# A change to a kernel

A Trainium2 kernel in raw Bass. Each change is traced through the code before it is run; then its result is given, and at the end why.

## The inputs

From the reference program:

~~~python
D_MODEL = 1024
BATCH = 1
SEQ = 512
DEPTH = 1
DEC_BATCH = 1
DEC_SEQ = 32
PAST_LEN = 256
CHUNK = 64
EPS = 1e-6
NEG = -1e30
N_HEADS_A = 16
N_KV_A = 4
GROUP_A = N_HEADS_A // N_KV_A
HEAD_DIM_A = D_MODEL // N_HEADS_A
WINDOW = 128
WIN_CHUNKS = WINDOW // CHUNK
BAND = (WIN_CHUNKS + 1) * CHUNK
N_HEADS_B = 4
DV_B = D_MODEL // N_HEADS_B
DK_B = DV_B // 2
GATE_RANK = 16
GATE_TAU = 16.0
GLA_BLOCK = 16
D_FF = (((8 * D_MODEL + 2) // 3 + 255) // 256) * 256
WA_Q = N_HEADS_A * HEAD_DIM_A
WA_KV = N_KV_A * HEAD_DIM_A
WB_K = N_HEADS_B * DK_B
WB_V = N_HEADS_B * DV_B
SPLIT_SIZES = (WA_Q, WA_KV, WA_KV, WB_K, WB_K, WB_V, WB_V, GATE_RANK, D_MODEL, D_MODEL)
SPLIT_POINTS = tuple(int(v) for v in np.cumsum(SPLIT_SIZES)[:-1])
P_IN = int(sum(SPLIT_SIZES))
kernel_name = "hybrid_swa_sink_gla_stream_step"
_drawn_inputs = setup_inputs
def setup_inputs(seed: int = 0) -> dict:
    key = jax.random.key(seed)
    ks = jax.random.split(key, 20)
    nrm = lambda k, shape, s: jax.random.normal(k, shape, jnp.float32) * s
    L = min(WINDOW, PAST_LEN)
    return {
        "x_prompt": nrm(ks[0], (BATCH, SEQ, D_MODEL), 1.0),
        "x_sample": nrm(ks[1], (DEC_BATCH, DEC_SEQ, D_MODEL), 1.0),
        "cache_swa_k": nrm(ks[2], (DEPTH, DEC_BATCH, L, N_KV_A, HEAD_DIM_A), 1.0),
        "cache_swa_v": nrm(ks[3], (DEPTH, DEC_BATCH, L, N_KV_A, HEAD_DIM_A), 1.0),
        "state_gla": nrm(ks[4], (DEPTH, DEC_BATCH, N_HEADS_B, DK_B, DV_B), 0.5),
        "w_in": nrm(ks[5], (DEPTH, D_MODEL, P_IN), D_MODEL ** -0.5),
        "w_a2": nrm(ks[6], (DEPTH, GATE_RANK, WB_K), GATE_RANK ** -0.5),
        "b_a": nrm(ks[7], (DEPTH, WB_K), 0.1),
        "g_q": 1.0 + nrm(ks[8], (DEPTH, HEAD_DIM_A), 0.02),
        "g_k": 1.0 + nrm(ks[9], (DEPTH, HEAD_DIM_A), 0.02),
        "sinks": nrm(ks[10], (DEPTH, N_HEADS_A), 0.5),
        "g_ob": 1.0 + nrm(ks[11], (DEPTH, DV_B), 0.02),
        "w_out": nrm(ks[12], (DEPTH, D_MODEL, D_MODEL), D_MODEL ** -0.5),
        "g_mix": 1.0 + nrm(ks[13], (DEPTH, D_MODEL), 0.02),
        "g_ffn": 1.0 + nrm(ks[14], (DEPTH, D_MODEL), 0.02),
        "w_gate": nrm(ks[15], (DEPTH, D_MODEL, D_FF), D_MODEL ** -0.5),
        "w_up": nrm(ks[16], (DEPTH, D_MODEL, D_FF), D_MODEL ** -0.5),
        "w_down": nrm(ks[17], (DEPTH, D_FF, D_MODEL), D_FF ** -0.5),
    }
def setup_inputs(seed=0):
    import zlib
    import numpy as np
    out = dict(_drawn_inputs(seed))
    spreads = {}
    factors = {'g_q': 40.533, 'sinks': 200.0, 'g_ob': 8.0, 'g_ffn': 4.048}
    for name, (base, spread) in spreads.items():
        noise = np.random.default_rng([zlib.crc32(name.encode()), seed]).standard_normal(out[name].shape)
        drawn = base * np.exp(spread * noise) if base else spread * noise
        out[name] = __import__('jax').numpy.asarray(drawn.astype(out[name].dtype))
    for name, factor in factors.items():
        out[name] = (out[name] * factor).astype(out[name].dtype)
    return out
~~~

## The kernel

This version passes the check below. Parts that the changes do not touch are left out, as marked.

~~~python
from contextlib import ExitStack
import numpy as np
import concourse.bass as bass
from concourse import mybir
F32 = mybir.dt.float32
F32R = mybir.dt.float32r
I32 = mybir.dt.int32
ALU = mybir.AluOpType
ACT = mybir.ActivationFunctionType
P = 128
D = 1024
SEQ = 512
DEC = 32
T = SEQ + DEC
TH = T // 2
KC = D // P
EPS = 1e-6
NEG = -1e30
HEADS_A, KV_A, HD = 16, 4, 64
CHUNK, WINDOW = 64, 128
HEADS_B, DK, DV = 4, 128, 256
RANK = 16
TAU = 16.0
FF = 2816
O_QA, O_KA, O_VA = 0, 1024, 1280
O_QB, O_KB, O_VB, O_RB = 1536, 2048, 2560, 3584
# ... lines 27 to 32 stand in the diff
SJ = NJ - 1
ROWS_ACT, ROWS_DVE = (0, 2, 4), (1, 3)
SCALE_ACT, SCALE_DVE = (0, 2), (1, 3, 4)
def input_tiles():
    tiles = [("a1", 0, [(O_A1, P)])]
    for h in range(HEADS_B):
        tiles += [("kB", h, [(O_KB + h * DK, P)]), ("qB", h, [(O_QB + h * DK, P)])]
        tiles += [("vB", 2 * h + f, [(O_VB + h * DV + f * P, P)]) for f in range(2)]
    tiles += [("kA", i, [(O_KA + i * P, P)]) for i in range(2)]
    tiles += [("vA", i, [(O_VA + i * P, P)]) for i in range(2)]
    tiles += [("qA", 4 * u + i, [(O_QA + (8 * u + i) * HD, HD), (O_QA + (8 * u + 4 + i) * HD, HD)])
              for u in range(2) for i in range(4)]
# ... lines 45 to 48 left out
IN_TILES = input_tiles()
N_IN = len(IN_TILES)
TILE_OF = {(kind, i): n for n, (kind, i, _) in enumerate(IN_TILES)}
OUT0 = N_IN
FF_GROUPS = [8, 8, 6]
GU0, DN0 = [], []
_n = OUT0 + KC
for _m in FF_GROUPS:
    GU0.append(_n)
    DN0.append(_n + 2 * _m)
    _n += 2 * _m + KC
N_TILES = _n
N_SMALL = 7
USES = [2 if kind in ("vB", "vA", "kA", "qA") else 1 for kind, _, _ in IN_TILES]
USES += [1] * (N_TILES - N_IN)
POST_TILES = [n for n in range(N_IN) if USES[n] == 2]
def uses_before(n):
    return sum(USES[m] for m in range(n % 2, n, 2))
UNITS = [(g, j, par) for g in range(KV_A) for j in range(NJ) for par in range(2)]
NU = len(UNITS)
NB = 4
LAG_T, LAG_V = 3, 4
UNIT0 = TILE_OF["ga", 1]
EARLY = 3
KEYS_OUT = TILE_OF["qA", 2]
BIAS0 = TILE_OF["qA", 1]
def gla_tile(h, step):
    return 7 + 4 * h + (0, 1, 1, 2)[step]
def gate_tile(h):
    return 1 + h // 2
GLA_INPUTS = [4 * h + (4 if h else 3) for h in range(HEADS_B)]
GLA_FINISH = [n + (2 if h == HEADS_B - 1 else 1) for h, n in enumerate(GLA_INPUTS)]
def norm_order():
    order = []
    for n in range(N_IN + 1):
        if n >= 1 and IN_TILES[n - 1][0] in ("kA", "qA"):
            order.append(("post", n - 1))
# ... lines 86 to 89 left out
    g, j, par = UNITS[u]
    heads = (4 * g + par, 4 * g + 2 + par)
    lo = P if j == 0 else 0
    hi = P + DEC if j == SJ else 2 * P
    return g, j, par, heads, TOK[j][1], lo, hi
def mixer_program(nc, x_prompt, x_sample, cache_k, cache_v, state, w_in, w_a2, b_a, g_q, g_k, sinks,
                  g_ob, w_out, g_mix, g_ffn, w_gate, w_up, w_down,
                  y_prompt, y_sample, nk_p, nv_p, ns_p, nk_s, nv_s, ns_s):
    with ExitStack() as ctx:
        def sem(name):
            return ctx.enter_context(nc.semaphore(name))
        def tensor(where, name, shape, dt=F32):
# ... lines 102 to 110 stand in the diff
        param = tensor(ctx, "param", [P, 24])
        eps = tensor(ctx, "eps", [P, 1])
        one = tensor(ctx, "one", [P, 1])
        sinkb = tensor(ctx, "sinkb", [P, HEADS_A])
        dist = tensor(ctx, "dist", [P, 2 * P])
        sq = tensor(ctx, "sq", [P, 2, T])
        rs = tensor(ctx, "rs", [P, T])
        rt = tensor(ctx, "rt", [P, T])
        rv = tensor(ctx, "rv", [P, T])
        G_MIX, G_FFN, B_A, G_OB, G_Q, G_K = 0, 8, 16, 20, 22, 23
        mix = ExitStack()
        obT = tensor(mix, "obT", [P, KC, T])
# ... lines 123 to 128 left out
        gla = ExitStack()
# ... lines 130 to 138 left out
        CB = tensor(gla, "CB", [P, HEADS_B, NJ, P + 1])
# ... lines 140 to 155 left out
        gla.close()
        att_mem = ExitStack()
# ... lines 158 to 171 left out
        att_mem.close()
        early = ExitStack()
        e_hi = tensor(early, "e_hi", [P, EARLY, T], F32R)
        e_lo = tensor(early, "e_lo", [P, EARLY, T], F32R)
        early.close()
        rows = ExitStack()
        ffn_work = ExitStack()
# ... lines 179 to 183 left out
        rows.close()
        tensor(ffn_work, "gap_rows", [P, 2 * KC, T])
        ft = tensor(ffn_work, "ft", [P, 2, T])
        fs = tensor(ffn_work, "fs", [P, 2, T])
        fa = tensor(ffn_work, "fa", [P, 2, T])
        fg = tensor(ffn_work, "fg", [P, 2, T])
        ytok = tensor(ffn_work, "ytok", [P, 2, NJ, P])
        ffn_work.close()
        mix.close()
        f_mem = ExitStack()
        f_hi = tensor(f_mem, "f_hi", [P, KC, T], F32R)
        f_lo = tensor(f_mem, "f_lo", [P, KC, T], F32R)
        f_mem.close()
        G = [ctx.enter_context(nc.psum_tensor(f"G{s}", [P, 2 * 512], F32)) for s in range(2)]
        X = [ctx.enter_context(nc.psum_tensor(f"X{s}", [P, 2 * 512], F32)) for s in range(2)]
        XB = [X[b // 2][:, 512 * (b % 2):512 * (b % 2) + 512] for b in range(4)]
        TURNED = [X[0], X[1], G[1]]
# ... lines 201 to 204 left out
        wload = [sem(f"wload{r}") for r in range(RING)]
        w_split = sem("w_split")
        pool_step = sem("pool_step")
        gemm_done = sem("gemm_done")
        set_free = [sem("set_free0"), sem("set_free1")]
# ... lines 210 to 213 left out
        hi_done = sem("hi_done")
# ... lines 215 to 273 left out
        silu_ok = sem("silu_ok")
        fs_ok = sem("fs_ok")
        fr_ok = sem("fr_ok")
        mid_hi_ok = sem("mid_hi_ok")
# ... lines 278 to 281 left out
        block = ctx.enter_context(nc.Block())
        @block.sync
        def _(sp):
            def load_rows(js):
                for j in js:
                    t0, nt = TOK[j]
                    src = x_sample[0] if j == SJ else x_prompt[0, t0:t0 + nt, :]
                    sp.dma_start(xtok[0:nt, j, :], src).then_inc(in_x[j], 16)
            load_rows(range(NJ))
            def twice(g):
                return g.unsqueeze(1).broadcast_to([1, 2, HD])
            for dst, src in [
                    (prow[G_MIX:G_MIX + 8, :], g_mix[0].rearrange("(r n) -> r n", n=P)),
                    (prow[G_FFN:G_FFN + 8, :], g_ffn[0].rearrange("(r n) -> r n", n=P)),
                    (prow[B_A:B_A + 4, :], b_a[0].rearrange("(r n) -> r n", n=P)),
                    (prow[G_OB:G_OB + 2, :], g_ob[0].rearrange("(r n) -> r n", n=P)),
                    (prow[G_Q:G_Q + 1, :].rearrange("r (a n) -> r a n", a=2), twice(g_q)),
                    (prow[G_K:G_K + 1, :].rearrange("r (a n) -> r a n", a=2), twice(g_k)),
                    (srow[:, :], sinks)]:
                sp.dma_start(dst, src).then_inc(in_small, 16)
            for n, (_kind, _i, runs) in enumerate(IN_TILES):
                if n == 1:
# ... lines 304 to 314 stand in the diff
                    for dst, src in [(wa2[:, :], w_a2[0]),
                                     (kc_tok[:, :], cache_k[0, 0].rearrange("t h d -> t (h d)")),
                                     (vc[:, :], cache_v[0, 0].rearrange("t h d -> t (h d)")),
                                     (Sin[:, :, :], state[0, 0].rearrange("h k v -> k h v"))]:
                        sp.dma_start(dst, src).then_inc(in_caches, 16)
# ... lines 320 to 328 stand in the diff
            sp.wait_ge(pt_done, NU)
            load_rows(range(NJ))
            stream(OUT0 + RING, KC // RING - 1, lambda i, t: block_of(w_out, 0, KC, (i + 1) * (RING * P) + t * P))
            f0 = 0
            for g, m in enumerate(FF_GROUPS):
                stream(GU0[g], 2 * m // RING, lambda i, t: block_of(
                    (w_gate, w_up)[t % 2], 0, KC, i * (2 * P) + (f0 + t // 2) * P))
                stream(DN0[g], KC // RING, lambda i, t: block_of(
                    w_down, f0 * P, m, i * (RING * P) + t * P), kc=m)
                f0 += m
        @block.gpsimd
        def _(pool):
            pool.memset(ident[:, :], 0.0).then_inc(pool_step, 1)
            pool.memset(cmask[:, :], 1.0).then_inc(pool_step, 1)
            pool.wait_ge(pool_step, 2)
            pool.affine_select(out=ident[:, :], in_=ident[:, :], compare_op=ALU.not_equal, fill=1.0,
                               base=0, pattern=[[-1, P]], channel_multiplier=1).then_inc(const_pool, 1)
            pool.iota(dist[:, :], pattern=[[-1, 2 * P]], base=P, channel_multiplier=1,
                      allow_small_or_imprecise_dtypes=True).then_inc(const_pool, 1)
            pool.affine_select(out=cmask[:, :], in_=cmask[:, :], compare_op=ALU.is_ge, fill=0.0,
                               base=0, pattern=[[1, P]], channel_multiplier=-1).then_inc(pool_step, 1)
            pool.wait_ge(pool_step, 3)
            cm = cmask[:, :].rearrange("p (b n) -> p b n", b=4)
# ... lines 352 to 358 stand in the diff
                low_part(n)
            with pool.Fori(1, N_TILES // RING) as i:
                for t in range(RING):
                    pool.wait_ge(hi_done, i * RING + (t + 1))
                    low_part(t)
            for n in range(N_TILES // RING * RING, N_TILES):
                pool.wait_ge(hi_done, n + 1)
                low_part(n % RING)
        @block.tensor
        def _(pe):
            def chunk(slot, ps, kc, last, b_hi, b_lo):
                for b in range(2):
                    cols = slice(b * TH, (b + 1) * TH)
# ... lines 372 to 378 stand in the diff
            pe.wait_ge(in_small, 16 * N_SMALL)
            pe.transpose(G[0][:, 0:24], prow[:, :], ident[0:24, 0:24])
            pe.matmul(G[0][:, 512:512 + HEADS_A], ones[0:1, :], srow[:, :], start=True, stop=True).then_inc(setup_pe, 1)
            def turn_input(c):
                if c % (KC // 2) == 0:
                    pe.wait_ge(x_scaled_act, len(SCALE_ACT) * (1 + c // (KC // 2)))
                    pe.wait_ge(x_scaled_dve, len(SCALE_DVE) * (1 + c // (KC // 2)))
                if c >= 3:
                    pe.wait_ge(h_ok, c - 2)
                for j, (t0, nt) in enumerate(TOK):
                    mm = pe.transpose(TURNED[c % 3][:, t0:t0 + nt], xtok[0:nt, j, c * P:(c + 1) * P],
                                      ident[0:nt, 0:nt])
                mm.then_inc(x_turned, 1)
            for c in range(3):
                turn_input(c)
            def gate_logits(h):
                pe.wait_ge(set_free[0], 1)
# ... lines 396 to 399 left out
                for b in range(2):
                    mm = pe.matmul(X[h % 2][:, 512 * b:512 * b + TH], wa2[:, h * DK:(h + 1) * DK],
                                   a1T[:, b * TH:(b + 1) * TH], start=True, stop=True)
                mm.then_inc(z_done, 1)
            def second_use(n):
                ps = G[n % 2]
                pe.wait_ge(set_free[n % 2], uses_before(n) + 1)
                if IN_TILES[n][0] in ("vB", "vA"):
                    for j, (t0, nt) in enumerate(TOK):
                        mm = pe.transpose(ps[0:nt, j * P:(j + 1) * P], raw[:, n % 2, t0:t0 + nt], ident[:, :])
                else:
                    for b in range(2):
                        mm = pe.matmul(ps[:, 512 * b:512 * b + TH], head_ones[:, :],
                                       sq[:, n % 2, b * TH:(b + 1) * TH], start=True, stop=True)
                mm.then_inc(post_done, 1)
# ... lines 415 to 431 left out
            def gla_updates(h):
                pe.wait_ge(gla_masked, h + 1)
                pe.wait_ge(gla_kot, h + 1)
                for f in range(2):
                    n = TILE_OF["vB", 2 * h + f]
                    pe.wait_ge(set_free[n % 2], uses_before(n) + 2)
# ... lines 438 to 442 left out
            def gla_outputs(h):
                pe.wait_ge(gla_state, h + 1)
                for f in range(2):
# ... lines 446 to 453 left out
                    mm = pe.matmul(XB[f][:, 0:DEC], Sin[:, h, v], qT[:, h % 2, SEQ:T], start=False, stop=True)
                mm.then_inc(gla_out, 1)
            def gla_squares(h):
                pe.wait_ge(gla_sum, h + 1)
                for b in range(2):
                    mm = pe.matmul(X[0][:, 512 * b:512 * b + TH], ones[:, :],
                                   sq[:, 0, b * TH:(b + 1) * TH], start=True, stop=True)
                mm.then_inc(gla_ssq, 1)
            def keys_out():
                pe.wait_ge(norm_done, NORMS.index(("post", TILE_OF["kA", 1])) + 1)
                pe.wait_ge(gla_norm, HEADS_B)
                for u in range(2):
                    pe.transpose(XB[0][:, u * P:(u + 1) * P], kAT[:, u, SEQ - P:SEQ], ident[:, :])
                    pe.transpose(XB[1][0:DEC, u * P:(u + 1) * P], kAT[:, u, SEQ:T], ident[:, :])
                    mm = pe.transpose(XB[2][:, u * P:(u + 1) * P], kc_tok[:, u * P:(u + 1) * P], ident[:, :])
                mm.then_inc(kt_done, 1)
            def unit_scores(u):
# ... lines 471 to 478 left out
                for a, head in enumerate(heads):
                    q = qAT[hf, 4 * (g // 2) + head % 4, t0:t0 + nq]
                    o = XB[u % 2][0:nq, a * 2 * P:(a + 1) * 2 * P]
                    if j == SJ:
                        pe.matmul(o[:, 0:P], q, kcT[hf, g // 2, :], start=True, stop=True)
                        mm = pe.matmul(o[:, P:P + DEC], q, kAT[hf, g // 2, SEQ:T], start=True, stop=True)
                    else:
                        mm = pe.matmul(o[:, lo:hi], q, kAT[hf, g // 2, t0 - P + lo:t0 - P + hi],
                                       start=True, stop=True)
                mm.then_inc(qk_done, 1)
            def unit_turn(u):
# ... lines 490 to 493 left out
                for a in range(2):
                    for kt in range(lo // P, 2):
                        nk = min(hi - kt * P, P)
                        c0 = (2 * a + kt) * P
                        mm = pe.transpose(XB[2][0:nk, c0:c0 + nq], prob[0:nq, u % NB, a, kt * P:kt * P + nk],
                                          ident[0:nq, 0:nq])
                mm.then_inc(pt_done, 1)
            def unit_values(u):
# ... lines 502 to 506 left out
                for kt in range(lo // P, 2):
# ... lines 508 to 512 left out
                    mm = pe.matmul(o, v, probT[0:nk, u % 2, :, kt, 0:nq], start=(kt == lo // P), stop=(kt == 1))
                mm.then_inc(pv_done, 1)
            beside = {}
            def put(n, k, step, *args):
                beside.setdefault((n, k), []).append((step, args))
# ... lines 518 to 538 left out
            for n in range(N_IN):
                pe.wait_ge(w_split, n + 1)
                if n >= 2:
                    pe.wait_ge(set_free[n % 2], uses_before(n))
                for kc in range(KC):
                    if n == 0:
                        if kc == 0:
                            pe.wait_ge(param_ok, 2)
                        pe.wait_ge(h_ok, kc + 1)
                    mm = chunk(n % RING, G[n % 2], kc, KC - 1, h_hi, h_lo)
                    if kc == KC - 1:
                        mm.then_inc(gemm_done, 1)
                    for step, args in beside.get((n, kc), ()):
                        step(*args)
            def turn_residual(i):
# ... lines 554 to 559 left out
                for j, (t0, nt) in enumerate(TOK):
                    mm = pe.transpose(X[0][:, t0:t0 + nt], xtok[0:nt, j, i * P:(i + 1) * P], ident[0:nt, 0:nt])
                mm.then_inc(xt_done, 1)
            for i in range(KC):
                n = OUT0 + i
                pe.wait_ge(w_split, n + 1)
                pe.wait_ge(set_free[n % 2], uses_before(n))
                for kc in range(KC):
                    if i == 0:
                        pe.wait_ge(m_lo_ok, kc + 1)
                    m_hi, m_lo = (e_hi, e_lo) if kc < EARLY else (h_hi, h_lo)
                    mm = chunk(n % RING, G[n % 2], kc, KC - 1, m_hi, m_lo)
                    if kc == KC - 1:
                        mm.then_inc(gemm_done, 1)
                    if i == 1 and kc == 2:
# ... lines 575 to 577 left out
            def turn_rows(i):
                n = DN0[-1] + i
                pe.wait_ge(set_free[n % 2], uses_before(n) + 1)
                if i >= 2:
                    pe.wait_ge(y_ok, i - 1)
                for j, (t0, nt) in enumerate(TOK):
                    mm = pe.transpose(X[i % 2][0:nt, j * P:(j + 1) * P], x2T[:, i, t0:t0 + nt], ident[:, :])
                mm.then_inc(yt_done, 1)
            for n in range(GU0[0], GU0[0] + RING):
                pe.wait_ge(w_split, n + 1)
                pe.wait_ge(set_free[n % 2], uses_before(n))
                for kc in range(KC):
                    if n == GU0[0]:
                        pe.wait_ge(f_ok, kc + 1)
                    mm = chunk(n % RING, G[n % 2], kc, KC - 1, f_hi, f_lo)
                    if kc == KC - 1:
                        mm.then_inc(gemm_done, 1)
                    if n == GU0[0] and kc == KC - 1:
                        pe.wait_ge(x2_sum, KC)
                        for b in range(2):
                            mm = pe.matmul(X[1][:, 512 * b:512 * b + TH], ones[:, :],
                                           rv[:, b * TH:(b + 1) * TH], start=True, stop=True)
                        mm.then_inc(x2_ssq, 1)
            for g, m in enumerate(FF_GROUPS):
                with pe.Fori(1 if g == 0 else 0, 2 * m // RING) as i:
                    for t in range(RING):
                        n = GU0[g] + t
                        pe.wait_ge(w_split, i * RING + (n + 1))
                        pe.wait_ge(set_free[n % 2], i * 2 + uses_before(n))
                        for kc in range(KC):
                            mm = chunk(n % RING, G[n % 2], kc, KC - 1, f_hi, f_lo)
                        mm.then_inc(gemm_done, 1)
                before = sum(FF_GROUPS[:g])
                if g < len(FF_GROUPS) - 1:
                    with pe.Fori(0, KC // RING) as i:
                        for t in range(RING):
                            n = DN0[g] + t
                            pe.wait_ge(w_split, i * RING + (n + 1))
                            pe.wait_ge(set_free[n % 2], i * 2 + uses_before(n))
                            for kc in range(m):
                                if t == 0:
                                    pe.wait_ge(mid_ok, before + kc + 1)
                                mm = chunk(n % RING, G[n % 2], kc, m - 1, h_hi, h_lo)
                            mm.then_inc(gemm_done, 1)
                else:
                    for i in range(KC):
                        n = DN0[g] + i
                        pe.wait_ge(w_split, n + 1)
                        pe.wait_ge(set_free[n % 2], uses_before(n))
                        for kc in range(m):
                            if i == 0:
                                pe.wait_ge(mid_ok, before + kc + 1)
                            mm = chunk(n % RING, G[n % 2], kc, m - 1, h_hi, h_lo)
                        mm.then_inc(gemm_done, 1)
                        if i >= 1:
                            turn_rows(i - 1)
                    turn_rows(KC - 1)
        @block.scalar
        def _(act):
            steps = [0]
            def link(ins):
                steps[0] += 1
                ins.then_inc(act_step, 1)
                act.wait_ge(act_step, steps[0])
            def high_part(n, turn=None):
                slot = n % RING
                if turn is None:
                    act.wait_ge(wload[slot], 32 * (n // RING + 1))
                    if n >= RING:
                        act.wait_ge(gemm_done, n - RING + 1)
# ... lines 648 to 654 stand in the diff
                nt = TOK[j][1]
                act.wait_ge(in_x[j], 16)
                if k >= 2:
                    act.wait_ge(x_sq, k - 1)
                act.activation((G[1], X[0])[k % 2][0:nt, :], xtok[0:nt, j, :], ACT.Square,
                               accum_out=rv[0:nt, j:j + 1]).then_inc(x_sq, 1)
            act.wait_ge(x_sq, len(ROWS_ACT))
            act.wait_ge(x_sums, len(ROWS_DVE))
            link(act.activation(rs[:, 0:NJ], rv[:, 0:NJ], ACT.Ln, scale=1.0 / D, bias=eps[:, :]))
            act.activation(rt[:, 0:NJ], rs[:, 0:NJ], ACT.Exp, scale=-0.5).then_inc(r_ok, 1)
            high_part(0)
            act.wait_ge(x_root, 1)
            for part in range(2):
                for j in SCALE_ACT:
                    x = xtok[0:TOK[j][1], j, part * D // 2:(part + 1) * D // 2]
                    act.activation(x, x, ACT.Copy, scale=rt[0:TOK[j][1], j:j + 1])\
                        .then_inc(x_scaled_act, 1)
            act.wait_ge(param_ok, 1)
            for c in range(KC):
                if c in (3, 6):
                    high_part(c // 3)
# ... lines 676 to 682 stand in the diff
                    act.wait_ge(z_ln, h)
                act.activation(h2(tB[:, 0:T]), halves(X[h % 2]), ACT.Abs,
                               bias=param[:, B_A + h:B_A + h + 1]).then_inc(z_abs, 1)
                act.wait_ge(z_abs, h + 1)
                link(act.activation(tB[:, 0:T], tB[:, 0:T], ACT.Exp, scale=-1.0))
                if h >= 1:
                    act.wait_ge(cum_ok, h)
                act.activation(tC[:, 0:T], tB[:, 0:T], ACT.Ln, bias=one[:, :]).then_inc(z_ln, 1)
            def gla_exps(h, part):
                if part == 0:
                    if h >= 2:
                        act.wait_ge(gla_state, h - 1)
                    act.wait_ge(cum_ok, HEADS_B)
                    act.activation(dec[:, h % 2, :], CB[:, h, :, P], ACT.Exp, scale=1.0 / TAU).then_inc(e_ok, 1)
                    act.wait_ge(d_ok, 5 * h + 1)
                    act.activation(tB[:, 0:T], tA[:, 0:T], ACT.Exp, scale=1.0 / TAU).then_inc(e_ok, 1)
                    act.activation(tC[:, 0:T], tA[:, 0:T], ACT.Exp, scale=-1.0 / TAU).then_inc(e_ok, 1)
                elif part == 1:
                    act.wait_ge(d_ok, 5 * h + 2)
                    act.activation(tB[:, 0:SEQ], tA[:, 0:SEQ], ACT.Exp, scale=1.0 / TAU).then_inc(e_ok, 1)
                    act.wait_ge(d_ok, 5 * h + 3)
                    act.activation(tC[:, 0:SEQ], tA[:, 0:SEQ], ACT.Exp, scale=1.0 / TAU).then_inc(e_ok, 1)
                else:
                    act.wait_ge(d_ok, 5 * h + 4)
                    act.activation(tB[:, 0:T], tA[:, 0:T], ACT.Exp, scale=1.0 / TAU).then_inc(e_ok, 1)
                    act.wait_ge(d_ok, 5 * h + 5)
                    act.activation(tC[:, :].rearrange("p (c n) -> p c n", n=P), CB[:, h, :, 1:P + 1],
                                   ACT.Exp, scale=1.0 / TAU).then_inc(e_ok, 1)
            def gla_copy_keys(h):
                act.wait_ge(gla_att, h + 1)
                link(act.activation(kot[:, 0:4, :], XB[3].rearrange("p (c n) -> p c n", c=4), ACT.Copy))
                act.activation(kot[0:DEC, SJ, :], XB[2][0:DEC, P:2 * P], ACT.Copy).then_inc(gla_kot, 1)
            def gla_copy_out(h):
                act.wait_ge(gla_out, h + 1)
                for f in range(2):
                    act.activation(obT[:, 2 * h + f, 0:SEQ], XB[2 + f], ACT.Copy)
                    ins = act.activation(obT[:, 2 * h + f, SEQ:T], XB[f][:, 0:DEC], ACT.Copy)
# ... lines 720 to 723 left out
            def root():
                link(act.activation(rs[:, :], rv[:, :], ACT.Ln))
                act.activation(rt[:, :], rs[:, :], ACT.Exp, scale=-0.5).then_inc(r_ok, 1)
            def free_raw(n):
                last = [m for m in POST_TILES if m < n and m % 2 == n % 2]
                if last and IN_TILES[last[-1]][0] in ("kA", "qA"):
                    act.wait_ge(norm_done, NORMS.index(("post", last[-1])) + 1)
                elif last:
                    act.wait_ge(post_done, POST_TILES.index(last[-1]) + 1)
            def read_out(n):
# ... lines 734 to 736 left out
                act.wait_ge(gemm_done, n + 1)
                if kind == "a1":
                    act.activation(h2(a1T[:, :]), ps[0:RANK], ACT.Copy).then_inc(set_free[s], 1)
                elif kind in ("kB", "qB"):
# ... lines 741 to 743 left out
                    act.activation(h2(dst), ps, ACT.Copy,
                                   scale=1.0 if kind == "kB" else float(DK) ** -0.5).then_inc(set_free[s], 1)
                elif kind in ("vB", "vA"):
                    free_raw(n)
                    act.activation(h2(raw[:, s, :]), ps, ACT.Copy).then_inc(set_free[s], 1)
                elif kind in ("kA", "qA"):
# ... lines 750 to 752 left out
                    act.activation(h2(raw[:, s, :]), ps, ACT.Copy).then_inc(set_free[s], 1)
                elif kind == "ga":
# ... lines 755 to 758 left out
                    act.activation(h2(gaT[:, i, :]), ps, ACT.Tanh, scale=0.5).then_inc(set_free[s], 1)
                elif kind == "rb":
                    if i >= 1:
                        act.wait_ge(set_free[s], uses_before(n))
                    act.activation(h2(th[:, 0, :]), ps, ACT.Tanh, scale=0.5).then_inc(tanh_ok, 1)
                elif kind == "gb":
                    if i >= 1:
                        act.wait_ge(gb_used, i)
                    act.activation(h2(th[:, 1, :]), ps, ACT.Tanh, scale=0.5).then_inc(set_free[s], 1)
            def keys_out():
                act.wait_ge(kt_done, 1)
                link(act.activation(kout[:, 0, :], XB[0][:, 0:2 * P], ACT.Copy))
                link(act.activation(kcT[:, :, :], XB[2][:, 0:2 * P].rearrange("p (u n) -> p u n", u=2), ACT.Copy))
                act.activation(kout[0:DEC, 1, :], XB[1][0:DEC, 0:2 * P], ACT.Copy).then_inc(kt_out, 1)
# ... lines 773 to 775 left out
                for i in range(2):
                    n = TILE_OF["vA", i]
                    act.wait_ge(set_free[n % 2], uses_before(n) + 2)
# ... lines 779 to 792 left out
            def unit_copy(u):
# ... lines 794 to 797 left out
                src = XB[2].rearrange("p (a k n) -> p a k n", a=2, k=2)
                if j < SJ and lo == 0:
                    act.activation(probT[:, u % 2, :, :, :], src, ACT.Copy).then_inc(pt_copied, 1)
                    return
                for kt in range(lo // P, 2):
                    nk = min(hi - kt * P, P)
                    ins = act.activation(probT[0:nk, u % 2, :, kt, 0:nq], src[0:nk, :, kt, 0:nq], ACT.Copy)
                ins.then_inc(pt_copied, 1)
            def slot(u):
# ... lines 807 to 810 left out
            def merged_high_part(i):
                act.wait_ge(m_ok, i + 1)
                dst = e_hi if i < EARLY else h_hi
                act.activation(dst[:, i, :], obT[:, i, :], ACT.Copy).then_inc(m_hi_ok, 1)
            for n in range(N_IN):
# ... lines 816 to 818 left out
                if n >= 1 and IN_TILES[n - 1][0] in ("kA", "qA"):
                    act.wait_ge(set_free[(n - 1) % 2], uses_before(n - 1) + 2)
                    root()
                roots = []
                for h in range(HEADS_B):
# ... lines 824 to 831 left out
                    if n == gla_tile(h, 3):
                        roots.append(h)
# ... lines 834 to 837 left out
                    act.preload_act_table_set(EXP_TANH)
                slot(2 * (n - UNIT0))
                if n == N_IN - 1:
                    act.wait_ge(m_ok, 2 * EARLY)
                    for i in range(EARLY):
                        merged_high_part(i)
                    act.wait_ge(gemm_done, N_IN)
                    for i in range(EARLY, EARLY + 2):
                        merged_high_part(i)
                read_out(n)
                if n == GLA_INPUTS[0]:
                    gla_exps(0, 1)
# ... lines 850 to 856 stand in the diff
                        states_out(h)
                        gla_copy_out(h)
                if n == KEYS_OUT:
# ... lines 860 to 866 stand in the diff
                act.wait_ge(xt_done, i + 1)
                if i >= 2:
                    act.wait_ge(set_free[n % 2], uses_before(n))
                act.activation(xTi[:, i % 2, :], X[0][:, 0:T], ACT.Copy).then_inc(xt_ok, 1)
                act.wait_ge(f_in, i + 1)
                if i >= 2:
# ... lines 873 to 879 stand in the diff
            act.preload_act_table_set(EXP_TANH)
            before = 0
            for g, m in enumerate(FF_GROUPS):
                with act.Fori(0, m // 2) as i:
                    for r in range(2):
# ... lines 885 to 900 stand in the diff
                    act.wait_ge(y_out[i % 2], 32 * (i // 2))
                link(act.activation(ytok[:, i % 2, 0:4, :], X[i % 2][:, 0:SEQ].rearrange("p (j n) -> p j n", n=P),
                                    ACT.Copy))
                act.activation(ytok[0:DEC, i % 2, SJ, :], X[i % 2][0:DEC, SEQ:SEQ + P], ACT.Copy).then_inc(y_ok, 1)
                act.wait_ge(y_ok, i + 1)
                c = slice(i * P, (i + 1) * P)
                act.dma_start(y_prompt[0, :, c].rearrange("(j p) n -> p j n", p=P), ytok[:, i % 2, 0:4, :])\
# ... lines 908 to 915 stand in the diff
            for s in range(2):
                act.wait_ge(y_out[s], 32 * KC // 2)
        @block.vector
        def _(dve):
            steps = [0]
            def link(ins):
                steps[0] += 1
                ins.then_inc(dve_step, 1)
                dve.wait_ge(dve_step, steps[0])
            def refine(x, r, t, done=None):
                link(dve.scalar_tensor_tensor(out=t, in0=x, scalar=-0.5, in1=r, op0=ALU.mult, op1=ALU.mult))
# ... lines 927 to 962 left out
            for c in range(KC):
                dve.wait_ge(h_hi_ok, c + 1)
                dve.scalar_tensor_tensor(out=h_lo[:, c, :], in0=TURNED[c % 3][:, 0:T],
                                         scalar=param[:, G_MIX + c:G_MIX + c + 1],
                                         in1=h_hi[:, c, :].bitcast(F32), op0=ALU.mult, op1=ALU.subtract)\
# ... lines 968 to 971 left out
            def gate_sums(h):
# ... lines 973 to 979 left out
                chunks = lambda t: t[:, 0:SEQ].rearrange("p (c n) -> p c n", n=P)
                link(dve.tensor_tensor(lab[:, 0:4, 1:P + 1], chunks(tA), chunks(tC), ALU.subtract))
                link(dve.tensor_tensor(lab[:, SJ, 1:DEC + 1], tA[:, SEQ:T], tC[:, SEQ:T], ALU.subtract))
# ... lines 983 to 986 left out
            def gla_inputs(h, part):
# ... lines 988 to 994 left out
                def from_boundary(w):
# ... lines 996 to 1001 left out
                    dve.tensor_tensor(d1, edge, cc[:, :, :, 0:w // 2], ALU.subtract)
                    dve.tensor_tensor(d2, cc[:, :, :, w // 2:w], edge, ALU.subtract).then_inc(d_ok, 1)
# ... lines 1004 to 1010 left out
                if part == 0:
                    for kind in ("kB", "qB"):
                        n = TILE_OF[kind, h]
                        dve.wait_ge(set_free[n % 2], uses_before(n) + 1)
# ... lines 1015 to 1018 left out
                    dve.tensor_tensor(by(32, tA[:, :].rearrange("p (c n) -> p c n", n=P), NJ), by(32, c, NJ),
                                      mid, ALU.subtract).then_inc(d_ok, 1)
# ... lines 1021 to 1030 left out
                last = CB[:, h, :, P:P + 1].broadcast_to([P, NJ, P])
                dve.tensor_tensor(tA[:, :].rearrange("p (c n) -> p c n", n=P), last, c, ALU.subtract)\
# ... lines 1033 to 1065 left out
            def mean_square(ps, scale, read):
                dve.tensor_scalar(h2(rv[:, :]), halves(ps), scale, EPS, ALU.mult, ALU.add).then_inc(*read)
# ... lines 1068 to 1082 left out
            def second_use(n):
# ... lines 1084 to 1086 left out
                if kind in ("vB", "vA"):
# ... lines 1088 to 1090 left out
                    dve.tensor_copy(dst[0:DEC, SJ, f], ps[0:DEC, SEQ:SEQ + P]).then_inc(set_free[s], 1)
                else:
                    mean_square(ps, 1.0 / HD, (set_free[s], 1))
                    dve.wait_ge(set_free[s], uses_before(n) + 2)
# ... lines 1095 to 1136 left out
            def unit_out(u):
                g, j, par, heads, nq, lo, hi = unit_shape(u)
                dve.wait_ge(pv_done, u + 1)
                for i in (2 * g, 2 * g + 1):
                    n = TILE_OF["ga", i]
                    dve.wait_ge(set_free[n % 2], uses_before(n) + 1)
                r = slice(par * HD, (par + 1) * HD)
                o = gaT[r, 2 * g:2 * g + 2, TOK[j][0]:TOK[j][0] + nq]
                src = XB[3][r, 0:2 * P].rearrange("p (a n) -> p a n", a=2)[:, :, 0:nq]
                dve.scalar_tensor_tensor(out=o, in0=o, scalar=1.0, in1=src, op0=ALU.add, op1=ALU.mult)\
                    .then_inc(oa_ok, 1)
            def slot(u):
# ... lines 1149 to 1154 left out
            def gates(n):
                kind, i, _ = IN_TILES[n]
                s = n % 2
                if kind == "rb":
                    dve.wait_ge(tanh_ok, i + 1)
                    dve.scalar_tensor_tensor(out=h2(rbu[:, :]), in0=h2(th[:, 0, :]), scalar=1.0,
                                             in1=halves(G[s]), op0=ALU.add, op1=ALU.mult)\
                        .then_inc(set_free[s], 1)
                    dve.wait_ge(set_free[s], uses_before(n) + 1)
                    link(dve.tensor_tensor(obT[:, i, :], obT[:, i, :], rbu[:, :], ALU.mult))
                elif kind == "gb":
                    dve.wait_ge(set_free[s], uses_before(n) + 1)
# ... lines 1167 to 1172 left out
            def merged_low_part(i):
                dve.wait_ge(m_hi_ok, i + 1)
                hi, lo = (e_hi, e_lo) if i < EARLY else (h_hi, h_lo)
                dve.tensor_tensor(lo[:, i, :], obT[:, i, :], hi[:, i, :].bitcast(F32), ALU.subtract)\
                    .then_inc(m_lo_ok, 1)
            merged = 0
            for n in range(N_IN):
# ... lines 1180 to 1197 left out
                slot(2 * (n - UNIT0))
                if n == N_IN - 1:
# ... lines 1200 to 1202 left out
                    dve.wait_ge(gemm_done, N_IN)
# ... lines 1204 to 1206 left out
                slot(2 * (n - UNIT0) + 1)
# ... lines 1208 to 1225 left out
            def f_low_part(c):
                dve.wait_ge(f_hi_ok, c + 1)
                dve.tensor_tensor(f_lo[:, c, :], x2g[:, c % 2, :], f_hi[:, c, :].bitcast(F32), ALU.subtract)\
# ... lines 1229 to 1231 left out
            for i in range(KC):
                n = OUT0 + i
                dve.wait_ge(gemm_done, n + 1)
                dve.wait_ge(xt_ok, i + 1)
                dve.tensor_tensor(h2(x2T[:, i, :]), halves(G[n % 2]), h2(xTi[:, i % 2, :]), ALU.add)\
                    .then_inc(set_free[n % 2], 1)
                dve.wait_ge(set_free[n % 2], uses_before(n) + 1)
# ... lines 1239 to 1255 left out
            for g, m in enumerate(FF_GROUPS):
                with dve.Fori(0, m // 2) as i:
                    for r in range(2):
                        n = GU0[g] + 2 * r
                        s, s1 = n % 2, (n + 1) % 2
                        gate = i * 2 + (before + r + 1)
                        dve.wait_ge(gemm_done, i * RING + (n + 1))
                        dve.tensor_tensor(h2(fg[:, r, :]), halves(G[s]), h2(rt[:, :]), ALU.mult)\
                            .then_inc(set_free[s], 1)
                        dve.wait_ge(set_free[s], i * 2 + (uses_before(n) + 1))
                        dve.wait_ge(silu_ok, gate)
                        dve.scalar_tensor_tensor(out=fs[:, r, :], in0=ft[:, r, :], scalar=1.0,
                                                 in1=fg[:, r, :], op0=ALU.add, op1=ALU.mult)\
# ... lines 1269 to 1274 left out
                        dve.wait_ge(gemm_done, i * RING + (n + 2))
                        dve.tensor_tensor(h2(fa[:, r, :]), h2(fs[:, r, :]), halves(G[s1]), ALU.mult)\
                            .then_inc(set_free[s1], 1)
                        dve.wait_ge(set_free[s1], i * 2 + (uses_before(n + 1) + 1))
                        dve.wait_ge(mid_hi_ok, gate)
                        at = bass.ds(i * 2 + r, 1)
                        dve.tensor_tensor(h_lo[:, at, :], fa[:, r:r + 1, :], h_hi[:, at, :].bitcast(F32),
                                          ALU.subtract).then_inc(mid_ok, 1)
                before += m
                with dve.Fori(0, KC // RING) as i:
                    for t in range(RING):
                        n = DN0[g] + t
                        dve.wait_ge(gemm_done, i * RING + (n + 1))
                        x = x2T[:, bass.ds(i * RING + t, 1), :].rearrange("p a (b n) -> p (a b) n", b=2)
                        dve.tensor_tensor(x, halves(G[n % 2]), x, ALU.add).then_inc(set_free[n % 2], 1)
# ... lines 1290 to 1293 left out
def kernel(**inputs):
# ... lines 1295 to 1298 left out
    for name in _INS:
        a = np.ascontiguousarray(inputs[name])
        arrays[f"in_{name}_dram"] = a
        args.append(nc.dram_tensor(f"in_{name}_dram", a.shape, mybir.dt.from_np(a.dtype),
                                   kind="ExternalInput").ap())
    for i, shape in enumerate(_OUTS):
        args.append(nc.dram_tensor(f"out_{i}_dram", shape, F32, kind="ExternalOutput").ap())
# ... lines 1306 to 1308 left out
~~~

## The check

Each version is built for the chip and then run in the instruction-level simulator with its race detector on. The run must end, and the outputs must be finite and agree with the reference within bounds. A version can fail by a data race, a semaphore race, a deadlock, NaN or inf, wrong values, a read of memory that it has not written, or a refusal by the build. The simulator fills memory that was never written with NaN and refuses most reads of bytes that still belong to an earlier tile.

## Change 1, to the kernel above

~~~diff
--- before.py
+++ after.py
@@ -27,6 +27,7 @@
 O_A1, O_GA, O_GB = 4608, 4624, 5648
 P_IN = 6672
 RING = 4
+AHEAD = RING - 1
 LN_EXP, EXP_TANH = "natural_log_exp_and_others", "exp_and_others"
 TOK = [(j * P, P) for j in range(SEQ // P)] + [(SEQ, DEC)]
 NJ = len(TOK)
@@ -102,9 +103,13 @@
             return where.enter_context(nc.sbuf_tensor(name, shape, dt))
         h_hi = tensor(ctx, "h_hi", [P, KC, T], F32R)
         h_lo = tensor(ctx, "h_lo", [P, KC, T], F32R)
-        wraw = tensor(ctx, "wraw", [P, RING, KC, P])
+        wraw, w_lo = [], []
+        for r in range(RING):
+            slot = ExitStack()
+            wraw.append(tensor(slot, f"wraw{r}", [P, KC, P]))
+            slot.close()
+            w_lo.append(tensor(ctx, f"w_lo{r}", [P, KC, P], F32R))
         w_hi = tensor(ctx, "w_hi", [P, RING, KC, P], F32R)
-        w_lo = tensor(ctx, "w_lo", [P, RING, KC, P], F32R)
         ident = tensor(ctx, "ident", [P, P])
         ones = tensor(ctx, "ones", [P, P])
         head_ones = tensor(ctx, "head_ones", [P, P])
@@ -304,11 +309,11 @@
                     sp.wait_ge(in_small, 16 * N_SMALL)
                     sp.wait_ge(in_x[SJ], 16)
                 if n >= RING:
-                    sp.wait_ge(w_split, n - RING + 1)
+                    sp.wait_ge(gemm_done, n - RING + 1)
                 at = 0
                 for col, width in runs:
                     src = w_in[0, :, col:col + width].rearrange("(k p) n -> p k n", p=P)
-                    sp.dma_start(wraw[:, n % RING, :, at:at + width], src).then_inc(
+                    sp.dma_start(wraw[n % RING][:, :, at:at + width], src).then_inc(
                         wload[n % RING], 32 // len(runs))
                     at += width
                 if n == RING - 1:
@@ -320,9 +325,9 @@
             def stream(n0, turns, source, kc=KC):
                 with sp.Fori(0, turns) as i:
                     for t in range(RING):
-                        sp.wait_ge(w_split, i * RING + (n0 + t - RING + 1))
+                        sp.wait_ge(gemm_done, i * RING + (n0 + t - RING + 1))
                         slot = (n0 + t) % RING
-                        sp.dma_start(wraw[:, slot, 0:kc, :], source(i, t)).then_inc(wload[slot], 32)
+                        sp.dma_start(wraw[slot][:, 0:kc, :], source(i, t)).then_inc(wload[slot], 32)
             def block_of(w, row0, kc, col):
                 return w[0, row0:row0 + kc * P, bass.ds(col, P)].rearrange("(k p) n -> p k n", p=P)
             stream(OUT0, 1, lambda i, t: block_of(w_out, 0, KC, t * P))
@@ -352,7 +357,7 @@
             pool.affine_select(out=cm, in_=cm, compare_op=ALU.is_ge, fill=0.0, base=0,
                                pattern=[[-32, 4], [0, 32]], channel_multiplier=1).then_inc(const_pool, 1)
             def low_part(slot):
-                pool.tensor_tensor(w_lo[:, slot, :, :], wraw[:, slot, :, :],
+                pool.tensor_tensor(w_lo[slot][:, :, :], wraw[slot][:, :, :],
                                    w_hi[:, slot, :, :].bitcast(F32), ALU.subtract).then_inc(w_split, 1)
             for n in range(RING):
                 pool.wait_ge(hi_done, n + 1)
@@ -372,7 +377,7 @@
                     o = ps[:, 512 * b:512 * b + TH]
                     pe.matmul(o, w_hi[:, slot, kc, :], b_hi[:, kc, cols], start=(kc == 0), stop=False)
                     pe.matmul(o, w_hi[:, slot, kc, :], b_lo[:, kc, cols], start=False, stop=False)
-                    mm = pe.matmul(o, w_lo[:, slot, kc, :], b_hi[:, kc, cols], start=False, stop=(kc == last))
+                    mm = pe.matmul(o, w_lo[slot][:, kc, :], b_hi[:, kc, cols], start=False, stop=(kc == last))
                 return mm
             pe.wait_ge(const_pool, 1)
             pe.wait_ge(const_dve, 1)
@@ -648,7 +653,7 @@
                 else:
                     act.wait_ge(wload[slot], turn * 32 + 32 * (n // RING + 1))
                     act.wait_ge(gemm_done, turn * RING + (n - RING + 1))
-                act.activation(w_hi[:, slot, :, :], wraw[:, slot, :, :], ACT.Copy).then_inc(hi_done, 1)
+                act.activation(w_hi[:, slot, :, :], wraw[slot][:, :, :], ACT.Copy).then_inc(hi_done, 1)
             act.preload_act_table_set(LN_EXP)
             act.wait_ge(const_dve, 3)
             for k, j in enumerate(ROWS_ACT):
@@ -676,7 +681,6 @@
                 act.wait_ge(x_turned, c + 1)
                 act.activation(h_hi[:, c, :], TURNED[c % 3][:, 0:T], ACT.Copy,
                                scale=param[:, G_MIX + c:G_MIX + c + 1]).then_inc(h_hi_ok, 1)
-            high_part(3)
             def gate_logs(h):
                 act.wait_ge(z_done, h + 1)
                 if h >= 1:
@@ -850,7 +854,7 @@
                 if n == GLA_FINISH[-1]:
                     gla_exps(HEADS_B - 1, 2)
                 if n < N_IN - 1:
-                    high_part(n + RING)
+                    high_part(n + AHEAD)
                 slot(2 * (n - UNIT0) + 1)
                 for h in range(HEADS_B):
                     if n == gla_tile(h, 2):
@@ -860,7 +864,7 @@
                     keys_out()
             for i in range(EARLY + 2, KC):
                 merged_high_part(i)
-            high_part(N_IN - 1 + RING)
+            high_part(N_IN - 1 + AHEAD)
             act.wait_ge(out_sem, 64)
             for i in range(KC):
                 n = OUT0 + i
@@ -873,7 +877,7 @@
                     act.wait_ge(x2_sum, i - 1)
                 act.activation(sq[:, i % 2, :], x2T[:, i, :], ACT.Square).then_inc(x2_sq, 1)
                 act.activation(f_hi[:, i, :], x2g[:, i % 2, :], ACT.Copy).then_inc(f_hi_ok, 1)
-                high_part(n + RING)
+                high_part(n + AHEAD)
             act.preload_act_table_set(LN_EXP)
             act.wait_ge(norm_done, len(NORMS) + 1)
             root()
@@ -885,16 +889,16 @@
                         n = GU0[g] + 2 * r
                         act.wait_ge(set_free[n % 2], i * 2 + (uses_before(n) + 1))
                         act.activation(ft[:, r, :], fg[:, r, :], ACT.Tanh, scale=0.5).then_inc(silu_ok, 1)
-                        high_part(n + RING, i)
+                        high_part(n + AHEAD, i)
                         act.wait_ge(set_free[(n + 1) % 2], i * 2 + (uses_before(n + 1) + 1))
                         act.activation(h_hi[:, bass.ds(i * 2 + r, 1), :], fa[:, r:r + 1, :], ACT.Copy)\
                             .then_inc(mid_hi_ok, 1)
-                        high_part(n + 1 + RING, i)
+                        high_part(n + 1 + AHEAD, i)
                 before += m
                 if g < len(FF_GROUPS) - 1:
                     with act.Fori(0, KC // RING) as i:
                         for t in range(RING):
-                            high_part(DN0[g] + t + RING, i)
+                            high_part(DN0[g] + t + AHEAD, i)
             def rows_out(i):
                 act.wait_ge(yt_done, i + 1)
                 if i >= 2:
@@ -908,8 +912,8 @@
                     .then_inc(y_out[i % 2], 16)
                 act.dma_start(y_sample[0, :, c], ytok[0:DEC, i % 2, SJ, :]).then_inc(y_out[i % 2], 16)
             for i in range(KC):
-                if DN0[-1] + RING + i < N_TILES:
-                    high_part(DN0[-1] + RING + i)
+                if DN0[-1] + AHEAD + i < N_TILES:
+                    high_part(DN0[-1] + AHEAD + i)
                 if i >= 1:
                     rows_out(i - 1)
             rows_out(KC - 1)
~~~

### Trace

1. Hunks in order.
   - Constant `AHEAD = RING - 1`, which is 3.
   - Allocation: four `wraw{r}`, each on an ExitStack closed at once, each followed by `w_lo{r}`. `w_hi` stays one tensor.
   - SP input loop and `stream`: the wait moves from `w_split` to `gemm_done` with the same counts, and the destination is `wraw[slot]`.
   - Pool `low_part`, PE `chunk` and ACT `high_part`: operand indexing only.
   - ACT: `high_part(3)` after the turned inputs goes away; every later `high_part(n + RING)` becomes `n + AHEAD`, through the projection, out, feed-forward and last down loops.

2. Memory. Each `wraw{r}` is 8·128·4 = 4096 bytes per partition, and `w_lo{r}` has the same size. With the scope closed first, `w_lo{r}` takes the bytes of `wraw{r}`, as the file's other closed stacks reuse memory. The footprint falls by 16 KiB. Later stacks keep their relative offsets, so their aliasing among themselves is unmoved.

3. Does in-place subtraction on Pool spoil its input? `pool.tensor_tensor(w_lo[slot][:, :, :], wraw[slot][:, :, :], w_hi..., ALU.subtract)` has output equal to in0, element for element, with the same pattern. Each element is read before it is written, and each Q7 core handles its own 16 partitions. All operands are in SBUF, which GpSimd may access. ACT must finish reading `wraw` first; Pool waits `hi_done` n+1, which the ACT copy itself increments. In order.

4. Can the load of tile n land on a `w_lo` that PE still reads? SP waits `gemm_done >= n - RING + 1`. For n=4 that is 1, so tile 0 is complete. For n=56, the stream gives 53+3-3 = 53, so tile 52 is complete. For the last, 128, it is 125, so tile 124 is complete. The increment sits on each tile's last matmul, and the Trainium skill's TensorE page says matmuls start and complete in program order, so all reads of that slot are over.

5. The old wait also covered ACT's and Pool's use of the slot. PE waits `w_split, n + 1` before tile n, Pool's increment follows `hi_done`, and ACT's follows `wload`. `gemm_done` n-3 therefore implies all three for tile n-4. The next increment of `wload[slot]` also comes after ACT's wait for the previous one, so no different increment can satisfy it.

6. Does each tile get exactly one high part, in order? The sizes are N_IN = 53, OUT0 = 53, GU0 = 61, 85, 109, DN0 = 77, 101, 121 and N_TILES = 129.
   - Setup gives 0, then 1 and 2 at c = 3 and 6.
   - The input loop, n = 0..51, gives 3..54. `high_part(N_IN - 1 + AHEAD)` is 55.
   - The out loop, n = 53..60, gives 56..63.
   - Group 0, four trips: 64, 65, 66, 67 up to 79. The down loop gives 80..87.
   - Group 1 gives 88..103, then 104..111.
   - Group 2, three trips: 112..123.
   - The last loop gives 124+i below 129, which is 124..128.

   There is no gap or repeat, and Pool's slot order 0,1,2,3 still matches.

7. Thresholds in the Fori form: for n=64, turn=0, the wait is `wload[0]` at 32·17, and slot 0 has loads 0,4,...,64, which are 17. `gemm_done` needs 61. For trip 3, n=67+12=79: 32·(16+1+3)=640, and slot 3 has 20 loads up to tile 79. These agree.

8. Deadlock in the input loop? ACT at iteration n has `read_out(n)` waiting `gemm_done` n+1, then `high_part(n + 3)`, whose load needs only `gemm_done` n. The load is therefore already permitted. Could something ACT awaits before `high_part(n+3)` come from PE at tile n+3 or later? PE tile n+3 needs `set_free[(n+3)%2]` at `uses_before(n+3)`, which counts tile n+1. That tile's first read is ACT's `read_out(n+1)`, followed for `rb` by a DVE read after ACT's `tanh_ok`. PE could not pass there before ACT finished iteration n in any case. Some `beside` placements are left out, but this bound does not depend on them.

9. The handover at tile 52: ACT waits for `m_ok` and `gemm_done` 53 before `high_part(55)`. PE already has tiles 53 and 54 split. PE in tile 53 waits `m_lo_ok`, supplied by DVE from `merged_high_part`, which ACT issues before 55. No loop.

10. Out loop: ACT at i waits `xt_done` i+1 before high part 56+i. The `turn_residual` placement is partly unprinted. Yet PE tile OUT0+i+2 needs the DVE add for i, which waits `xt_ok` i+1, so that turn has to come before tile i+2. Tile i+2 itself is already split by then. SP issues 53..56 before `pt_done` and `load_rows`; load 57 then needs `gemm_done` 54. Closed.

11. Feed-forward start: PE's static tiles 61..64 now need tile 64 from ACT's first trip. ACT first waits for the normalisation, whose `x2_ssq` PE produces after tile 61, then for DVE's read of tile 61, then runs `high_part(64)`. Its load needs `gemm_done` 61. Tile 65 follows tile 62; tile 66 comes after the read of 63, which was split in the out loop. Tile 67 comes after the read of 64, which is already split. In the middle trip the same offsets hold. At tile 77 `mid_ok` 8 comes from `mid_hi_ok`, incremented before `high_part(79)`. Clear.

12. End: i=0 does 124 and needs `gemm_done` 121. `rows_out(0)` follows 125 and needs `turn_rows(0)` after tile 122, already split. `rows_out(3)` follows 128, and its turn comes after tile 125. PE's `y_ok` waits call for rows two turns earlier. No cycle.

13. Group 2 down tiles load only `[:, 0:6, :]`, while ACT and Pool process all eight rows. Rows 6 and 7 now hold earlier `w_lo` residuals rather than raw weights. Who wrote them? Pool did, for tile n-4, and PE's wait plus `gemm_done` orders that before ACT's read. They are finite, and `for kc in range(m)` never multiplies them.

14. Weighing: the riskiest new access is SP's DMA into `wraw[slot]` over a live `w_lo[slot]`, closed by `sp.wait_ge(gemm_done, n - RING + 1)` and its `stream` form. Arithmetic is unchanged, the high parts keep the full sequence, and no wait cycle appears. The forecast is that the version passes, with residual doubt only over left-out lines.

Verdict before the run: it passes the check (chance of passing: 92 in 100).

### Result

The version read memory that it had not written, or went out of bounds.

~~~text
RuntimeError: Attempt to read data for sbuf tensor wraw1 (id: 10) accessed memory that's potentially conflicting with
  - w_lo1 (line 103, 
~~~

## Trying a fix

The message, cut after "line 103,", refuses a read of `wraw1` because bytes in it still belong to `w_lo1`. Step 13 saw this read but judged it only by finiteness, order and use. `DN0[2]` is 121, and 121 % 4 = 1. For that tile SP writes `wraw[slot][:, 0:kc, :]` with kc = 6, while `high_part` reads all eight rows. Pool last wrote rows 6 and 7, as `w_lo1`, for tile 117. The new shared allocation set this off; before it, those rows kept older raw weights. All tiles 121 to 128 have the slip, and `low_part` repeats the read. Every row read must first be rewritten through `wraw`. SP's `stream` is the one place serving both readers; narrowing them would split their `Fori` loops, since tile 120 needs eight rows and 121 six.

~~~diff
--- before.py
+++ after.py
@@ -323,10 +323,13 @@
                                      (Sin[:, :, :], state[0, 0].rearrange("h k v -> k h v"))]:
                         sp.dma_start(dst, src).then_inc(in_caches, 16)
-            def stream(n0, turns, source, kc=KC):
+            def stream(n0, turns, source, kc=KC, spare=None):
                 with sp.Fori(0, turns) as i:
                     for t in range(RING):
                         sp.wait_ge(gemm_done, i * RING + (n0 + t - RING + 1))
                         slot = (n0 + t) % RING
-                        sp.dma_start(wraw[slot][:, 0:kc, :], source(i, t)).then_inc(wload[slot], 32)
+                        sp.dma_start(wraw[slot][:, 0:kc, :], source(i, t)).then_inc(
+                            wload[slot], 32 if kc == KC else 16)
+                        if kc < KC:
+                            sp.dma_start(wraw[slot][:, kc:KC, :], spare(i, t)).then_inc(wload[slot], 16)
             def block_of(w, row0, kc, col):
                 return w[0, row0:row0 + kc * P, bass.ds(col, P)].rearrange("(k p) n -> p k n", p=P)
@@ -340,5 +343,6 @@
                     (w_gate, w_up)[t % 2], 0, KC, i * (2 * P) + (f0 + t // 2) * P))
                 stream(DN0[g], KC // RING, lambda i, t: block_of(
-                    w_down, f0 * P, m, i * (RING * P) + t * P), kc=m)
+                    w_down, f0 * P, m, i * (RING * P) + t * P), kc=m, spare=lambda i, t: block_of(
+                        w_down, 0, KC - m, i * (RING * P) + t * P))
                 f0 += m
         @block.gpsimd
~~~

Rows 6 and 7 of tiles 121 to 128 now receive finite `w_down` rows through `wraw`, after the same `gemm_done` wait, and PE never multiplies them. The two loads add 16 each, so every tile still adds 32 and ACT's thresholds hold; the two-run `qA` loads already count this way. No space is added. Remaining risks are the second dynamic column expression in the SP loop and a fault hidden behind this one; tiles before 121 apparently ran clean. Chance of passing: 88 in 100.

The patched version passed the check.

The run confirms that rewriting rows 6 and 7 through `wraw` before ACT and Pool read them removes the refusal, and that the two increments of 16 meet the waits for 32; the patched version was not run on a chip. It cures the fault: the stale reads are gone, no wait is added, and the shared bytes and `AHEAD` stay. It costs 1 MiB of extra loads over eight tiles. PE never multiplies the rows they fill, so they change no output and serve only the check's rule on reads.

## Why change 1 failed

The deciding rule is the check's own: it refuses most reads of bytes that still belong to another tensor, whatever their value and whoever uses the result. Before the change `wraw` shared no bytes with `w_lo`, so a partial load left only older `wraw` rows behind. By the code a chip would not be harmed: the reads come after Pool's write, and `for kc in range(m)` leaves the two rows out of every product.

The trace in hindsight. Step 13 reached the exact place and closed it wrongly. It asked whether the leftover bytes were finite, ordered and unused by PE. Those answers concern values, order and use; they do not meet the check's separate rule on ownership. Taking `high_part` for tile 121 and asking under which name rows 6 and 7 of slot 1 were last written shows the refusal before any run.

Step 3 tested the in-place subtraction for element order, for the cores' partitions and for its wait on ACT, and left aside whether all eight rows of in0 had been reloaded as `wraw`. Step 14 then ranked SP's DMA over a live `w_lo[slot]` as the riskiest access; the risk lay in the read that follows a partial reload.

The wait thresholds and the tile sequence in steps 4, 6 and 7 recount correctly, and the patched version leaves them as they are: its split load still adds 32 per tile.

To carry over. When two tensors are made to share bytes, compare the extent of each reload with the extent of each read that follows, for the shortest tile too, and name the last writer of every byte read. Under this check, most reads of finite leftovers still fail if these were written under the other name, even when nobody uses the result.
